# A change to a kernel

A Trainium2 kernel in raw Bass. Each change is traced through the code before it is run; then its result is given, and at the end why.

## The inputs

From the reference program:

~~~python
D_MODEL = 1024
BATCH = 1
SEQ = 512
DEPTH = 2
HEAD_DIM = 64
D_FF = 2816
D_PLE = 256
ATTN_Q_HEADS = 8
ATTN_KV_HEADS = 2
ATTN_GROUP = ATTN_Q_HEADS // ATTN_KV_HEADS
WINDOW = 128
ROPE_THETA = 500000.0
ROPE_DIM = HEAD_DIM // 4
MLSTM_HEADS = 4
MLSTM_CHUNK = 64
MLSTM_CONV = 4
GATE_CAP = 15.0
RWKV_HEADS = 4
RWKV_W_RANK = 64
RWKV_A_RANK = 64
RWKV_G_RANK = 128
RWKV_GN_EPS = 64e-5
NORM_EPS = 1e-6
NEG_INF = -1e30
ATTN_W = ATTN_Q_HEADS * HEAD_DIM
KV_W = ATTN_KV_HEADS * HEAD_DIM
MLSTM_W = MLSTM_HEADS * HEAD_DIM
RWKV_W = RWKV_HEADS * HEAD_DIM
D_MIX = ATTN_W + MLSTM_W + RWKV_W
ATTN_COLS = ATTN_W + 2 * KV_W
MLSTM_COLS = 4 * MLSTM_W + 2 * MLSTM_HEADS
RWKV_COLS = 3 * RWKV_W + RWKV_W_RANK + RWKV_A_RANK + RWKV_G_RANK
D_IN = ATTN_COLS + MLSTM_COLS + RWKV_COLS
DEPTH_2 = 1
N_HEADS_A = 8
N_KV_A = 2
GQA_GROUP = N_HEADS_A // N_KV_A
N_HEADS_B = 8
WIDTH_A = N_HEADS_A * HEAD_DIM
WIDTH_B = N_HEADS_B * HEAD_DIM
KV_WIDTH_A = N_KV_A * HEAD_DIM
CONV_WIDTH = 3
def setup_inputs(seed=0):
    out = dict(first_inputs(seed))
    for name, value in second_inputs(seed + 1).items():
        if name != "x":
            out[name + "_2"] = value
    return out
def setup_inputs(seed=0):
    import zlib
    import numpy as np
    out = dict(_drawn_inputs(seed))
    spreads = {}
    factors = {'attn_sinks': 6.024,
     'mlstm_i_bias': 8.0,
     'rwkv_k_k': 7.556,
     'rwkv_ln_b': 5.182,
     'ln_ffn2_post': 2.792,
     'ln_ple_pre': 3.942,
     'qa_norm_g_2': 8.0,
     'ka_norm_g_2': 8.0,
     'qb_norm_g_2': 6.523,
     'kb_norm_g_2': 8.0,
     'outa_norm_g_2': 4.639,
     'outb_norm_g_2': 4.156,
     'norm2_g_2': 3.239,
     'conv_b_2': 8.0}
    for name, (base, spread) in spreads.items():
        noise = np.random.default_rng([zlib.crc32(name.encode()), seed]).standard_normal(out[name].shape)
        drawn = base * np.exp(spread * noise) if base else spread * noise
        out[name] = __import__('jax').numpy.asarray(drawn.astype(out[name].dtype))
    for name, factor in factors.items():
        out[name] = (out[name] * factor).astype(out[name].dtype)
    return out
~~~

## The kernel

This version passes the check below. Parts that the changes do not touch are left out, as marked.

~~~python
from contextlib import ExitStack
import numpy as np
import concourse.bass as bass
from concourse import mybir
F32 = mybir.dt.float32
I32 = mybir.dt.int32
F32R = mybir.dt.float32r
ACT = mybir.ActivationFunctionType
ALU = mybir.AluOpType
AX = mybir.AxisListType.X
P = 128
S = 512
D = 1024
# ... lines 14 to 17 left out
DH = 64
NT = S // P
# ... lines 20 to 23 left out
CHUNK = 64
# ... lines 25 to 28 left out
MIX_TILES, KEPT_TILES = 23, 18
PLE = 256
VEC = {}
# ... lines 32 to 46 left out
MATS = ("ident", "ones", "halves", "swap", "strict_low", "strict_up", "incl_up", "causal")
# ... lines 48 to 54 left out
    def sb(self, name, shape, dt=F32):
        return self.ctx.enter_context(self.nc.sbuf_tensor(f"{self.name}_{name}", shape, dt))
    def keep_slot(self, slot):
        at = self.c.space_at + slot * 2 * D * 4
        self.sb(f"until_slot{slot}", [P, (at - self.nc.sbuf_base) // 4 + 2 * D])
    def sem(self, name):
        s = self.sem_ctx.enter_context(self.nc.semaphore(f"{self.name}_{name}"))
        self.sems.append(s)
        return s
# ... lines 64 to 83 left out
        self.eng, self.sem, self.n = eng, sem, 0
# ... lines 85 to 114 left out
        self.n, self.slot, self.after, self.src = n, slot, after, src
# ... lines 116 to 161 left out
def products_down(nc, c, bank, n, x_hi, x_lo, first, final, halves=(0, 1)):
    W = c.W
    for i, (x, part) in enumerate(((x_hi, W.hi(n)), (x_hi, W.lo(n)), (x_lo, W.hi(n)))):
        for half in halves:
# ... lines 166 to 171 left out
    def __init__(self, c, t, post, half=False, bank=lambda n: 2 * n):
        self.c, self.t, self.post, self.half, self.bank = c, t, post, half, bank
# ... lines 174 to 241 left out
    def __init__(self, c, turn, srcs, slots, order, segments, before=None):
        self.c, self.turn, self.order, self.segments, self.before = c, turn, order, segments, before
# ... lines 244 to 273 left out
        self.c, self.d0, self.rows = c, len(c.W.units), len(srcs)
# ... lines 275 to 533 left out
        at = VEC["conv"] + 4 * (3 - back) + n - MQ_T
# ... lines 535 to 543 left out
        c, bank = self.c, self.c.ps[:, self.bank(n), :]
# ... lines 545 to 604 left out
        c, bank = self.c, self.c.ps[:, self.bank(n), :]
# ... lines 606 to 791 left out
AK_T, AQ_T, AV_T, R_T, MV_T, GATE_T, MQ_T, MO_T = 0, 1, 5, 6, 14, 16, 17, 21
# ... lines 793 to 795 left out
HEADS, GROUP, WIN = 8, 4, 128
ROPE_PARTNER = [(i + 8) % 16 + 16 * (i // 16) for i in range(32)]
AXIAL_PARTNER = [(i + 16) % 32 for i in range(32)]
class WindowAttention:
    SCALE = DH ** -0.5
    FIRST_BANK, SCORE_BANK, VALUE_BANK, TURN_BANK = 2, 4, 6, 7
    def __init__(self, st, c, proj, l, window_masks):
        self.st, self.c, self.proj, self.window_masks = st, c, proj, window_masks
# ... lines 804 to 808 left out
        self.k_hi, self.k_lo = st.sb("k_hi", [P, 2, S], F32R), st.sb("k_lo", [P, 2, S], F32R)
        self.q_both = st.sb("q_both", [P, 3, S], F32R)
        self.v_tok = st.sb("v_tok", [P, NT, 2, DH + 1])
        self.sinks = st.sb("sinks", [P, HEADS])
        self.top, self.neg_top = st.sb("top", [P, 2, NT]), st.sb("neg_top", [P, 2, NT], F32R)
        self.diag = st.sb("diag", [P, NT, P], F32R)
        self.sink_exp, self.share = st.sb("sink_exp", [P, 2, NT, 1]), st.sb("share", [P, 2, NT, 1])
        self.probs = st.sb("probs", [P, NT, 2 * WIN])
        self.o_tok = st.sb("o_tok", [P, NT, 2, DH])
        self.loaded, self.consts, self.ones_set = st.sem("loaded"), st.sem("consts"), st.sem("ones_set")
        self.sinks_ready, self.turned, self.cos_done = st.sem("sinks_ready"), st.sem("partner_turned"), st.sem("cos_done")
        self.sin_done, self.roped = st.sem("sin_done"), st.sem("roped")
        self.v_turned, self.v_copied = st.sem("v_turned"), st.sem("v_copied")
        self.k_firsts, self.k_ready, self.q_firsts = st.sem("k_firsts"), st.sem("k_ready"), st.sem("q_firsts")
        self.q_ready, self.rough, self.rough_read = st.sem("q_ready"), st.sem("rough"), st.sem("rough_read")
        self.tops, self.diag_ready, self.scored = st.sem("tops"), st.sem("diag_ready"), st.sem("scored")
        self.exps, self.sink_exps, self.pv_done = st.sem("exps"), st.sem("sink_exps"), st.sem("pv_done")
        self.summed, self.inverted, self.normed = st.sem("summed"), st.sem("inverted"), st.sem("normed")
# ... lines 827 to 840 left out
    def rough_scores(self, pe, nc, h):
        c = self.c
        pe.wait_ge(self.q_ready, h + 1)
        if h % GROUP == 0:
            pe.wait_ge(self.k_ready, 2 * (h // GROUP + 1))
        if h == 0:
            pe.wait_ge(self.consts, 3)
        else:
            pe.wait_ge(self.rough_read, h)
        for b in range(2):
            bank = self.FIRST_BANK + b
            mask = self.masks_r[:, 0:2, :] if b == 0 else self.masks_r[:, 1:2, :].to_broadcast([P, 2, 2 * WIN])
            nc.tensor.matmul(c.ps[:, bank, :], self.ident_r[:, :], mask, start=True, stop=False)
            for n in (2 * b, 2 * b + 1):
                at, first = (n % 2) * 2 * WIN, max(n - 1, 0)
                m = nc.tensor.matmul(c.ps[:, bank, at + (first - n + 1) * P:at + 2 * P],
                                     self.q_both[:, h % 3, n * P:(n + 1) * P],
                                     self.k_hi[:, h // GROUP, first * P:(n + 1) * P], start=False, stop=(n % 2 == 1))
        m.then_inc(self.rough, 1)
    def scores(self, pe, nc, h):
        c = self.c
        if h:
            pe.wait_ge(self.exps, 2 * h)
        for b in range(2):
            bank = self.SCORE_BANK + b
            nc.tensor.matmul(c.ps[:, bank, :], self.ident_r[:, :], self.masks_r[:, 2:3, :].to_broadcast([P, 2, 2 * WIN]),
                             start=True, stop=False)
            for j in (2 * b, 2 * b + 1):
                last = min(j + 2, NT)
                o = c.ps[:, bank, (j % 2) * 2 * P:(j % 2) * 2 * P + (last - j) * P]
                for k in (self.k_hi, self.k_lo):
                    nc.tensor.matmul(o, k[:, h // GROUP, j * P:(j + 1) * P], self.q_both[:, h % 3, j * P:last * P],
                                     start=False, stop=False)
                if j == 0:
                    pe.wait_ge(self.diag_ready, h + 1)
                m = nc.tensor.matmul(o, self.ones_r[:, :], self.diag[:, j:last, :], start=False, stop=(j % 2 == 1))
            m.then_inc(self.scored, 1)
# ... lines 878 to 894 left out
            m = nc.tensor.transpose(c.ps[:, self.TURN_BANK, n * P:(n + 1) * P], self.o_tok[:, n, :, :], c.mat["ident"])
# ... lines 896 to 925 left out
        half = self.half_of(h)
        nc.scalar.copy(self.q_both[half, h % 3, :], self.c.proj[half, AQ_T + h // 2, :]).then_inc(self.q_firsts, 1)
    def first_of_k(self, act, nc, g):
        for half in range(2):
# ... lines 930 to 973 left out
    def scalar_end(self, act, nc):
        self.copy_out(act, nc, HEADS // 2 - 1)
# ... lines 976 to 992 left out
        for half in range(2):
# ... lines 994 to 1015 left out
        nc.vector.tensor_tensor(self.diag[:, :, :], c.mat["ident"].unsqueeze(1).to_broadcast([P, NT, P]),
                                self.neg_top[:, h % 2, :].bitcast(F32).unsqueeze(2).to_broadcast([P, NT, P]),
                                ALU.mult).then_inc(self.diag_ready, 1)
# ... lines 1019 to 1062 left out
        self.st, self.c, self.proj, self.attention = st, c, proj, attention
# ... lines 1064 to 1237 left out
M_HEADS = 4
R_HEADS = 4
# ... lines 1240 to 1242 left out
def recurrence_stage(nc, c, l, selectors, loras, chunk_masks, mixout):
    with Stage(nc, c, f"rec{l}") as st:
# ... lines 1245 to 1252 left out
        X = st.sb("x", [P, 2, R_HEADS, 2, DH])
# ... lines 1254 to 1265 left out
        var_root, normed, turned_back = st.sem("var_root"), st.sem("normed"), st.sem("turned_back")
# ... lines 1267 to 1273 left out
        v_tok = st.sb("v_tok", [P, NT, M_HEADS, DH + 1])
# ... lines 1275 to 1278 left out
        v_turned, u_turned, low_turned, max_spread = st.sem("v_turned"), st.sem("u_turned"), st.sem("low_turned"), st.sem("max_spread")
        v_copied, u_copied, floored = st.sem("v_copied"), st.sem("u_copied"), st.sem("floored")
# ... lines 1281 to 1287 left out
        half = lambda i: slice(DH * (i % 2), DH * (i % 2) + DH)
        vcol = lambda name, j: c.vec[:, VEC[name] + j:VEC[name] + j + 1]
        heads = [(h, h // 2, half(h)) for h in range(R_HEADS)]
        SQ_BANK, T_BANK, Y_BANK, SCORE_BANK, MAX_BANK, SUM_BANK = 0, 1, 4, 5, 6, 7
# ... lines 1292 to 1298 left out
        with nc.Block() as block:
# ... lines 1300 to 1479 left out
                def scores(h, s):
                    i, p0 = NT * h + s, DH * (h % 2)
                    if i:
                        pe.wait_ge(weighted, i)
                    else:
                        pe.wait_ge(v_copied, 1)
                    nc.tensor.matmul(c.ps[:, SCORE_BANK, 0:S - s * P], qk[p0:p0 + DH, 2 + h // 2, s * P:(s + 1) * P],
                                     qk[p0:p0 + DH, h // 2, s * P:S], start=True, stop=True).then_inc(s_done, 1)
# ... lines 1488 to 1505 left out
                        m = nc.tensor.transpose(c.ps[:, (MAX_BANK, SUM_BANK)[j], n * P:(n + 1) * P], hid[:, n, 2 * j:2 * j + 2, :], c.mat["ident"])
# ... lines 1507 to 1575 left out
            def _(act):
# ... lines 1577 to 1599 left out
                def widen(n):
                    if n == 1:
                        act.wait_ge(padded, 1)
                    if n >= 4:
                        act.wait_ge(y_done, (n - 4) // 2 + 1)
                    act.wait_ge(state_ready, n + 1)
                    for q in range(2):
                        m = nc.scalar.copy(wide[half(q), n % 4, :, half(q)], state[half(q), n, :, :])
                    m.then_inc(widened, 1)
# ... lines 1609 to 1631 left out
                def head_roots(j):
                    act.wait_ge(h_summed, 2 * (j + 1))
                    nc.scalar.activation(m_root[:, :, 2 * j:2 * j + 2], m_squares[:, :, 2 * j:2 * j + 2], ACT.Sqrt, bias=c.eps[:, 0:1],
                                         scale=1.0 / DH).then_inc(h_rooted, 1)
# ... lines 1636 to 1698 left out
            def _(dve):
# ... lines 1700 to 1794 left out
                def exponent(h, s):
                    i, col = NT * h + s, u_col[:, s, h:h + 1]
                    dve.wait_ge(max_spread, h + 1)
                    dve.wait_ge(u_copied, 1)
                    if i >= 2:
                        dve.wait_ge(weighted, i - 1)
                    nc.vector.tensor_scalar(weight[:, i % 2, 0:S - s * P], c.ps[:, MAX_BANK, s * P:S], col, col,
                                            ALU.max, ALU.subtract).then_inc(below_ready, 1)
# ... lines 1803 to 1826 left out
                def head_norm(j):
# ... lines 1828 to 1913 left out
A_Q, A_K, A_V, B_Q, B_K, B_V = 0, 4, 5, 6, 10, 14
SPAN = 2 * S - P
TOP_ROWS = slice(DH, DH + NT)
def operands_of(h):
    half = lambda i: slice(DH * (i % 2), DH * (i % 2) + DH)
    if h < HEADS:
        g = h // GROUP
        return A_Q + h // 2, half(h), A_K, half(g), g, g
    b = h - HEADS
    return B_Q + b // 2, half(h), B_K + b // 2, half(h), HEADS // GROUP + b, HEADS // GROUP + b
NORM_A = [(A_Q + t, "qa") for t in range(4)] + [(A_K, "ka")]
NORM_B = [tile for t in range(4) for tile in ((B_Q + t, "qb"), (B_K + t, "kb"))]
def widen_head_factors(nc, c, wide, i):
    return nc.scalar.copy(wide[:, i % 2, :, :, :], c.head_inv[:, i, :, :].unsqueeze(3).to_broadcast([P, NT, 2, DH]))
def spread_head_factors(nc, c, bank, wide, i):
# ... lines 1929 to 1942 stand in the diff
        self.cos_done, self.sin_done, self.first_hi = st.sem("cos_done"), st.sem("sin_done"), st.sem("first_hi")
        self.v_turned, self.v_copied, self.ones_set = st.sem("v_turned"), st.sem("v_copied"), st.sem("ones_set")
    def wait_tile(self, eng, n):
        eng.wait_ge(self.c.stored, self.proj.s0 + n + 1)
    def in_order(self, tile):
        return self.NA + (2 * (tile - B_Q) if tile < B_K else 2 * (tile - B_K) + 1)
    def gpsimd(self, pool, nc):
        c = self.c
# ... lines 1951 to 1956 stand in the diff
        for n in range(NT):
            at = (i * NT + n) * 2
            m = nc.tensor.matmul(c.ps[:, self.SUM_BANK, at:at + 2], self.sq[:, count % 2, n * P:(n + 1) * P],
                                 c.mats[:, MATS.index("halves"), 0:P:DH], start=True, stop=True)
        m.then_inc(self.summed, 1)
# ... lines 1962 to 1971 stand in the diff
            self.sums(pe, nc, 2 * n - 8, 2 * n - 8)
# ... lines 1973 to 1975 left out
        if n == 7:
            self.values_back(pe, nc, 0)
        if 8 <= n < 8 + self.NA:
            t = n - 8
            pe.wait_ge(self.widened, t + 1)
            if t >= 2:
                pe.wait_ge(self.normed, t - 1)
            spread_head_factors(nc, c, self.SPREAD_BANKS[t % 2], self.wide, t).then_inc(self.spread, 1)
        if 9 <= n < 17:
# ... lines 1985 to 1997 stand in the diff
            act.wait_ge(self.summed, count - 1)
        self.wait_tile(act, tile)
        nc.scalar.activation(self.sq[:, count % 2, :], c.proj[:, tile, :], ACT.Square).then_inc(self.squared, 1)
    def roots(self, act, nc, first, last):
        act.wait_ge(self.summed, last)
        nc.scalar.activation(self.root[:, first:last, :, :], self.c.ps[:, self.SUM_BANK, first * 2 * NT:last * 2 * NT],
                             ACT.Sqrt, bias=self.c.eps[:, 0:1], scale=1.0 / DH).then_inc(self.rooted, 1)
# ... lines 2005 to 2012 stand in the diff
            self.square(act, nc, 2 * n - 6, 2 * n - 6)
# ... lines 2014 to 2016 left out
        if n == 6:
            self.roots(act, nc, 0, self.NA)
        if 7 <= n < 7 + self.NA:
# ... lines 2020 to 2027 left out
        if n == 8:
            self.copy_values(act, nc, 0)
        if n == 14:
# ... lines 2031 to 2055 stand in the diff
        nc.vector.scalar_tensor_tensor(out=c.proj[:, tile, :], in0=c.proj[:, tile, :],
                                       scalar=c.vec2[:, VEC2[gain]:VEC2[gain] + 1], in1=c.ps[:, self.SPREAD_BANKS[t % 2], :],
                                       op0=ALU.mult, op1=ALU.mult).then_inc(self.normed, 1)
    def rotate(self, dve, nc, t):
        c = self.c
        dve.wait_ge(self.normed, t + 1)
# ... lines 2062 to 2074 left out
    def vector_after(self, dve, nc, n):
        c, NA = self.c, self.NA
        if n == 6:
            dve.wait_ge(self.rooted, 1)
            nc.vector.reciprocal(c.head_inv[:, 0:NA, :, :], self.root[:, 0:NA, :, :]).then_inc(self.inverted, 1)
        if 8 <= n < 8 + NA:
            self.norm(dve, nc, n - 8)
        if 9 <= n < 9 + NA:
            self.rotate(dve, nc, n - 9)
        if n == 15:
            self.first_head_lo(dve, nc)
# ... lines 2086 to 2091 stand in the diff
    def bank(self, n):
        return self.order[n] if n < SLOTS else n % 2
    def before_in_bank(self, n):
        return n - 2 if n >= SLOTS + 2 else None
    def tensor_with(self, pe, nc, head_norm):
# ... lines 2097 to 2099 left out
        head_norm.tensor_end(pe, nc)
    def scalar_with(self, act, nc, head_norm):
        c, W = self.c, self.c.W
        W.hi_to(act, nc, self.u0 + EARLY)
        for n in range(self.tiles):
            act.wait_ge(W.done, self.u0 + n + 1)
            nc.scalar.copy(c.proj[:, n, :], c.ps[:, self.bank(n), :]).then_inc(c.stored, 1)
# ... lines 2107 to 2113 stand in the diff
        for n in range(SLOTS, self.tiles):
            W.lo_to(dve, nc, min(self.u0 + n + 3, self.end()))
            head_norm.vector_after(dve, nc, n)
def full_attention_stage(nc, c, biases, following):
    TOTAL = 2 * HEADS
    with Stage(nc, c, "attn2") as st:
        ident_r = st.sb("ident_r", [P, P], F32R)
        bias = st.sb("bias", [P, 2, SPAN])
        k_hi = [st.sb(f"k_hi{i}", [TOP_ROWS.stop, S], F32R) for i in range(2)]
        st.keep_slot(OPERANDS_AT)
        probs = st.sb("probs", [P, 2, NT, S])
# ... lines 2125 to 2129 left out
        top, neg_top = st.sb("top", [P, 2, NT]), st.sb("neg_top", [P, 2, NT], F32R)
# ... lines 2131 to 2133 left out
        rough, rough_read, tops, tops_turned = st.sem("rough"), st.sem("rough_read"), st.sem("tops"), st.sem("tops_turned")
        tops_ready, ones_set = st.sem("tops_ready"), st.sem("ones_set")
# ... lines 2136 to 2150 stand in the diff
        def last_with_keys(g):
            return max(h for h in range(TOTAL) if operands_of(h)[4] == g)
        def bias_of(parts, h, i):
            return parts[:, (h - HEADS) % 3, (NT - 1 - i) * P:(NT - 1 - i) * P + S]
        with nc.Block() as block:
            @block.sync
            def _(sp):
# ... lines 2158 to 2162 left out
            def _(pool):
                for keys in k_hi:
                    nc.gpsimd.memset(keys[TOP_ROWS, :].bitcast(F32), 1.0).then_inc(ones_set, 1)
                st.zero_stale()
# ... lines 2167 to 2174 stand in the diff
                            pe.wait_ge(consts, 1)
                        if h >= HEADS:
                            pe.wait_ge(bias_hi_ready, h - HEADS + 1)
                    if u >= 2:
                        pe.wait_ge(rough_read, u - 1)
                    m = nc.tensor.matmul(c.ps[:, u % 2, :], q_hi_of(h)[:, i * P:(i + 1) * P], keys,
                                         start=True, stop=(h < HEADS))
                    if h >= HEADS:
                        m = nc.tensor.matmul(c.ps[:, u % 2, :], ident_r[:, :], bias_of(bias_hi, h, i), start=False, stop=True)
                    m.then_inc(rough, 1)
                def scores(h, j):
                    v, g = NT * h + j, operands_of(h)[4]
                    o, keys = c.ps[:, 2 + v % 3, :], slice(j * P, (j + 1) * P)
                    if v >= 3:
                        pe.wait_ge(exps, v - 2)
                    nc.tensor.matmul(o, keys_of(g)[:, keys], q_hi_of(h), start=True, stop=False)
                    if h >= HEADS:
                        if j == 0:
# ... lines 2193 to 2206 stand in the diff
                                        c.mat["ident"]).then_inc(tops_turned, 1)
                def values(h, tiles):
                    v = operands_of(h)[5]
                    pe.wait_ge(exps, NT * (h + 1))
                    if h >= 2:
                        pe.wait_ge(normed, h - 1)
                    for n in tiles:
                        at = n * (DH + 1)
# ... lines 2215 to 2217 left out
                    if n == NT - 1:
                        m.then_inc(pv_done, 1)
                def turn_back(t):
                    pe.wait_ge(normed, 2 * t + 2)
                    if t:
                        pe.wait_ge(out_copied, t)
                    pe.wait_ge(b_normed, min(2 * t + 4, HEADS))
# ... lines 2225 to 2251 stand in the diff
                turn_back(HEADS - 1)
            @block.scalar
            def _(act):
                def widen(b):
                    if b >= 2:
                        act.wait_ge(spread, b - 1)
                    widen_head_factors(nc, c, wide, len(NORM_A) + b).then_inc(widened, 1)
                def copy_out(t):
                    act.wait_ge(transposed, t + 1)
                    nc.scalar.copy(c.y[:, t, :], c.ps[:, 7, :]).then_inc(out_copied, 1)
                def first_parts(h):
                    q, q_rows, k, k_rows, g, _ = operands_of(h)
                    if h >= HEADS:
                        act.wait_ge(b_normed, 2 * ((h - HEADS) // 2) + 2)
                    if h >= 3:
                        act.wait_ge(scored, NT * (h - 2))
                    for half in (slice(0, DH), slice(DH, P)):
                        nc.scalar.copy(q_hi[half, h % 3, :], c.proj[q_rows, q, :]).then_inc(firsts, 1)
                    if new_keys(h) is not None:
                        if g >= 3:
# ... lines 2272 to 2283 stand in the diff
                        first_parts(h + 2)
                    b = h + 2 - HEADS
                    if 0 <= b < HEADS:
                        act.wait_ge(loaded[b % 2], 16 * (b // 2 + 1))
                        if b >= 3:
# ... lines 2289 to 2299 stand in the diff
                        act.wait_ge(out_copied, 2)
                        following.first_hi(act, nc)
                copy_out(HEADS - 1)
# ... lines 2303 to 2322 stand in the diff
                    o = c.ps[:, 5 + h % 2, 0:NT * (DH + 1)].rearrange("p (n d) -> p n d", n=NT)
                    nc.vector.reciprocal(share[:, h % 2, :, :], o[:, :, DH:DH + 1]).then_inc(inverted, 1)
# ... lines 2325 to 2327 left out
                    nc.vector.tensor_tensor(o_tok[:, :, h % 2, :], o[:, :, 0:DH],
                                            share[:, h % 2, :, :].to_broadcast([P, NT, DH]), ALU.mult).then_inc(normed, 1)
                def rests(h):
                    q, q_rows, k, k_rows, g, _ = operands_of(h)
                    dve.wait_ge(firsts, firsts_by(h))
                    nc.vector.tensor_tensor(q_rest[0:DH, h % 3, :], c.proj[q_rows, q, :], q_hi[q_rows, h % 3, :].bitcast(F32),
                                            ALU.subtract).then_inc(operands, 1)
                    if new_keys(h) is not None:
# ... lines 2336 to 2346 stand in the diff
                            maximum(h + 1, i)
                        lowered(h + 1)
                    if h >= 2:
                        normalise(h - 2)
                    if h < HEADS:
                        tile, gain = NORM_B[h]
                        dve.wait_ge(spread, h + 1)
                        nc.vector.scalar_tensor_tensor(out=c.proj[:, tile, :], in0=c.proj[:, tile, :],
                                                       scalar=c.vec2[:, VEC2[gain]:VEC2[gain] + 1], in1=c.ps[:, 7, :],
                                                       op0=ALU.mult, op1=ALU.mult).then_inc(b_normed, 1)
# ... lines 2357 to 2361 left out
                    if 0 <= b < HEADS:
                        dve.wait_ge(bias_hi_ready, b + 1)
                        nc.vector.tensor_tensor(bias_lo[:, b % 3, :], bias[:, b % 2, :], bias_hi[:, b % 3, :].bitcast(F32),
                                                ALU.subtract).then_inc(bias_ready, 1)
# ... lines 2366 to 2370 left out
class SecondOut(MixOut):
# ... lines 2372 to 2388 left out
    def scaled_hi(self, act, nc, k):
        c = self.c
        nc.scalar.activation(self.hi(k), c.y[:, k, :], ACT.Copy,
                             scale=c.vec2[:, VEC2["outa"] + k:VEC2["outa"] + k + 1]).then_inc(c.y_split, 1)
# ... lines 2393 to 2401 left out
    def first_lo(self, dve, nc):
# ... lines 2403 to 2436 left out
    def scalar(self, act, nc):
# ... lines 2438 to 2449 left out
        nc.scalar.activation(c.group_root[:, :], c.ps[:, 7, 0:2 * NT], ACT.Sqrt, bias=c.eps[:, 0:1],
                             scale=2.0 / D).then_inc(c.group_rooted, 1)
# ... lines 2452 to 2490 left out
class ConvFfn(Ffn):
    def tap(self, n, i):
        at = VEC2["conv"] + 4 * n + i
# ... lines 2494 to 2509 left out
    def scalar(self, act, nc):
# ... lines 2511 to 2516 left out
        for n in range(UP):
# ... lines 2518 to 2525 left out
            nc.scalar.activation(c.conv[:, n % 4, :], c.ps[:, self.bank(n), :], ACT.Identity, bias=self.tap(n, 3),
                                 scale=self.tap(n, 1)).then_inc(c.middle, 1)
# ... lines 2528 to 2584 left out
def first_block(nc, c, start, ffn, proj, following, consts):
    with Stage(nc, c, "dense_start") as st:
        attention = WindowAttention(st, c, proj, 0, consts["window_masks"])
        factors = RwkvFactors(st, c, proj, attention, 0, consts["loras"], consts["reset"])
        with nc.Block() as block:
            @block.sync
            def _(sp):
# ... lines 2592 to 2600 left out
            def _(pool):
# ... lines 2602 to 2606 left out
            def _(pe):
# ... lines 2608 to 2615 left out
            def _(act):
# ... lines 2617 to 2624 left out
            def _(dve):
# ... lines 2626 to 2631 left out
def middle_block(nc, c, name, mixout, ffn2, ple, ffn1, proj, following, table=None, layer=0, consts=None):
    with Stage(nc, c, name) as st:
        after_ple = ffn1 or proj
        if ffn1 is None:
            head_norm = HeadNorm(st, c, proj)
# ... lines 2637 to 2639 left out
        with nc.Block() as block:
            @block.sync
            def _(sp):
# ... lines 2643 to 2659 left out
            def _(pool):
# ... lines 2661 to 2667 left out
            def _(pe):
# ... lines 2669 to 2684 left out
            def _(act):
# ... lines 2686 to 2698 left out
            def _(dve):
# ... lines 2700 to 2711 left out
def last_block(nc, c, out2, conv, out):
    with Stage(nc, c, "dense_end") as st:
# ... lines 2714 to 2717 left out
        with nc.Block() as block:
            @block.sync
            def _(sp):
# ... lines 2721 to 2724 left out
            def _(pool):
                st.zero_stale()
            @block.tensor
            def _(pe):
# ... lines 2729 to 2734 left out
            def _(act):
# ... lines 2736 to 2738 left out
            def _(dve):
# ... lines 2740 to 2743 left out
def place(nc, c, ctx):
    def sb(name, shape, dt=F32):
        return ctx.enter_context(nc.sbuf_tensor(name, shape, dt))
    c.ps = ctx.enter_context(nc.psum_tensor("ps", [P, 8, S], F32))
    c.x = sb("x", [P, NT, D])
    c.mats = sb("mats", [P, len(MATS), P])
    c.mat = {m: c.mats[:, i, :] for i, m in enumerate(MATS)}
    c.vecs, c.vec2 = sb("vecs", [P, DEPTH, NVEC]), sb("vec_2", [P, NVEC2])
    c.eps, c.half_pi, c.freq = sb("eps", [P, 3]), sb("half_pi", [P, 1]), sb("freq", [P, 1])
# ... lines 2753 to 2759 left out
    c.proj = sb("proj", [P, KEPT_TILES + 8, S])
    def at(name, shape, offset, dt=F32):
        return nc.alloc_sbuf_tensor_at(name, shape, dt, offset=base + offset)
# ... lines 2763 to 2768 stand in the diff
    c.squares = at("y_squares", [P, KD, S], H_AT)
    c.y_early = [at(f"y_early{k}", [P, 2, S], offset, F32R) for k, offset in enumerate((SPACE_AT, TEMPS - 4096))]
    c.y = at("y", [P, KD, S], TEMPS)
    c.soft, c.gates = c.y[0:4, 4:6, :], c.y[0:4, 6:8, :]
    c.yg, c.hn = at("y_gained", [P, D], TEMPS), at("h_tokens", [P, D], TEMPS + 4096)
    c.pos_i = at("pos_i", [P, S], TEMPS, I32)
    c.s, c.p = at("act_s", [P, 2, S], TEMPS + 8192), at("act_p", [P, 2, S], TEMPS + 12288)
# ... lines 2776 to 2782 left out
    def sem(name):
        s = ctx.enter_context(nc.semaphore(f"dense_{name}"))
        held.append(s)
        return s
# ... lines 2787 to 2803 left out
        sem, held = signals(nc, c, ctx)
# ... lines 2805 to 2807 left out
        ffn1, proj, mixout, ffn2, ple = [], [], [], [], []
# ... lines 2809 to 2820 left out
        c.v_tok = spare[:, 0:ends[0]].rearrange("p (n h d) -> p n h d", n=NT, h=2 + HEADS)
# ... lines 2822 to 2842 left out
def rows(w):
# ... lines 2844 to 2954 left out
~~~

## The check

Each version is built for the chip and then run in the instruction-level simulator with its race detector on. The run must end, and the outputs must be finite and agree with the reference within bounds. A version can fail by a data race, a semaphore race, a deadlock, NaN or inf, wrong values, a read of memory that it has not written, or a refusal by the build. The simulator fills memory that was never written with NaN and refuses most reads of bytes that still belong to an earlier tile.

## Change 1, to the kernel above

~~~diff
--- before.py
+++ after.py
@@ -1929,14 +1929,29 @@
     for n in range(NT):
         m = nc.tensor.transpose(c.ps[:, bank, n * P:(n + 1) * P], wide[:, i % 2, n, :, :], c.mat["ident"])
     return m
+def write_top_rows(nc, c, rows, bank):
+    return nc.vector.tensor_tensor(rows.rearrange("p (n q) -> p n q", n=NT),
+                                   c.ps[0:NT, bank, S - P:S].unsqueeze(1).to_broadcast([NT, NT, P]),
+                                   c.mats[0:NT, MATS.index("ident"), 0:NT].unsqueeze(2).to_broadcast([NT, NT, P]), ALU.mult)
+def values_to_tokens(nc, c, bank, tile):
+    for n in range(NT):
+        m = nc.tensor.transpose(c.ps[:, bank, n * P:(n + 1) * P], c.proj[:, tile, n * P:(n + 1) * P], c.mat["ident"])
+    return m
+def copy_token_values(nc, c, bank, j):
+    return nc.scalar.copy(c.v_tok[:, :, 2 * j:2 * j + 2, 0:DH],
+                          c.ps[:, bank, :].rearrange("p (n h d) -> p n h d", n=NT, h=2))
 class HeadNorm:
-    SUM_BANK, SPREAD_BANKS, VALUE_BANKS = 4, (2, 3), (5, 2, 3, 6, 7)
+    SUM_BANK, SPREAD_BANKS, VALUE_BANKS = 4, (2, 3), (5, 5, 4)
+    ROUGH_BANKS, TOP_BANK = (2, 3, 6, 7), 7
     TILES, NA = NORM_A + NORM_B, len(NORM_A)
     def __init__(self, st, c, proj):
         self.c, self.proj = c, proj
         self.sq, self.root = st.sb("sq", [P, 2, S]), st.sb("root", [P, len(self.TILES), NT, 2])
         self.turned_sin, self.rotated = st.sb("turned_sin", [P, 2, S]), st.sb("rotated", [P, 2, S])
         self.wide = st.sb("wide", [P, 2, NT, 2, DH])
+        self.top, self.neg_top, self.unread = st.sb("top", [P, NT]), st.sb("neg_top", [P, NT]), st.sb("unread", [P, 1])
+        self.first_lo, self.rough, self.tops_found = st.sem("first_lo"), st.sem("rough"), st.sem("tops_found")
+        self.tops_low, self.tops_turned = st.sem("tops_low"), st.sem("tops_turned")
         self.squared, self.summed, self.rooted = st.sem("squared"), st.sem("summed"), st.sem("rooted")
         self.inverted, self.widened, self.spread = st.sem("inverted"), st.sem("widened"), st.sem("spread")
         self.normed, self.turned, self.roped = st.sem("normed"), st.sem("turned"), st.sem("roped")
@@ -1951,6 +1966,8 @@
         pool.wait_ge(c.W.done, self.proj.u0 + EARLY)
         nc.gpsimd.memset(c.v_tok[:, :, :, DH:DH + 1], 1.0).then_inc(self.ones_set, 1)
         pool.wait_ge(self.ones_set, 1)
+        nc.gpsimd.memset(c.first_k_hi[TOP_ROWS, :].bitcast(F32), 1.0).then_inc(self.ones_set, 1)
+        pool.wait_ge(self.ones_set, 2)
     def sums(self, pe, nc, i, count):
         c = self.c
         pe.wait_ge(self.squared, count + 1)
@@ -1962,10 +1979,7 @@
     def values_back(self, pe, nc, j):
         c, tile = self.c, A_V if j == 0 else B_V + j - 1
         self.wait_tile(pe, tile)
-        for n in range(NT):
-            m = nc.tensor.transpose(c.ps[:, self.VALUE_BANKS[j], n * P:(n + 1) * P], c.proj[:, tile, n * P:(n + 1) * P],
-                                    c.mat["ident"])
-        m.then_inc(self.v_turned, 1)
+        values_to_tokens(nc, c, self.VALUE_BANKS[j], tile).then_inc(self.v_turned, 1)
     def tensor_after(self, pe, nc, n):
         c = self.c
         if n in (4, 5):
@@ -1985,13 +1999,20 @@
             if n == 9:
                 pe.wait_ge(self.rooted, 1)
             self.sums(pe, nc, self.in_order(n - 3), n - 4)
-        if n >= 16:
-            if n == 16:
-                pe.wait_ge(self.normed, self.NA)
-            self.values_back(pe, nc, n - 15)
+        if n == 16:
+            pe.wait_ge(self.normed, self.NA)
+            pe.wait_ge(self.first_lo, 2)
+            for i, bank in enumerate(self.ROUGH_BANKS):
+                nc.tensor.matmul(c.ps[:, bank, :], c.first_q[:, 0, i * P:(i + 1) * P], c.first_k[:, :], start=True,
+                                 stop=True).then_inc(self.rough, 1)
+            pe.wait_ge(self.v_copied, 1)
+            self.values_back(pe, nc, 1)
+            pe.wait_ge(self.rooted, 2)
+            self.values_back(pe, nc, 2)
     def tensor_end(self, pe, nc):
-        self.values_back(pe, nc, 3)
-        self.values_back(pe, nc, 4)
+        pe.wait_ge(self.tops_low, 1)
+        nc.tensor.transpose(self.c.ps[0:NT, self.TOP_BANK, S - P:S], self.neg_top[:, :],
+                            self.c.mat["ident"]).then_inc(self.tops_turned, 1)
     def square(self, act, nc, tile, count):
         c = self.c
         if count >= 2:
@@ -2005,8 +2026,7 @@
     def copy_values(self, act, nc, j):
         c = self.c
         act.wait_ge(self.v_turned, j + 1)
-        nc.scalar.copy(c.v_tok[:, :, 2 * j:2 * j + 2, 0:DH],
-                       c.ps[:, self.VALUE_BANKS[j], :].rearrange("p (n h d) -> p n h d", n=NT, h=2)).then_inc(self.v_copied, 1)
+        copy_token_values(nc, c, self.VALUE_BANKS[j], j).then_inc(self.v_copied, 1)
     def scalar_after(self, act, nc, n):
         c = self.c
         if n in (3, 4):
@@ -2031,25 +2051,34 @@
             self.first_head_hi(act, nc)
         if n == 16:
             self.roots(act, nc, self.NA, len(self.TILES))
-        if n == 17:
+            nc.scalar.activation(self.unread[:, :], c.eps[:, 0:1], ACT.Exp)
             self.copy_values(act, nc, 1)
-    def scalar_end(self, act, nc):
-        for j in range(2, 5):
-            self.copy_values(act, nc, j)
+            self.copy_values(act, nc, 2)
     def first_head_hi(self, act, nc):
         c, (q, q_rows, k, k_rows, _, _) = self.c, operands_of(0)
         act.wait_ge(self.roped, self.NA)
         for half in (slice(0, DH), slice(DH, P)):
             nc.scalar.copy(c.first_q[half, 0, :], c.proj[q_rows, q, :]).then_inc(self.first_hi, 1)
         nc.scalar.copy(c.first_k[k_rows, :], c.proj[k_rows, k, :]).then_inc(self.first_hi, 1)
+        nc.scalar.copy(c.first_k_hi[0:DH, :], c.proj[k_rows, k, :])
     def first_head_lo(self, dve, nc):
         c, (q, q_rows, k, k_rows, _, _) = self.c, operands_of(0)
         other = slice(DH - k_rows.start, P - k_rows.start)
         dve.wait_ge(self.first_hi, 3)
-        for half in (slice(0, DH), slice(DH, P)):
-            nc.vector.tensor_tensor(c.first_q[half, 1, :], c.proj[q_rows, q, :], c.first_q[q_rows, 0, :].bitcast(F32),
-                                    ALU.subtract)
-        nc.vector.tensor_tensor(c.first_k[other, :], c.proj[k_rows, k, :], c.first_k[k_rows, :].bitcast(F32), ALU.subtract)
+        nc.vector.tensor_tensor(c.first_k[other, :], c.proj[k_rows, k, :], c.first_k[k_rows, :].bitcast(F32),
+                                ALU.subtract).then_inc(self.first_lo, 1)
+        nc.vector.tensor_tensor(c.first_q[0:DH, 1, :], c.proj[q_rows, q, :], c.first_q[q_rows, 0, :].bitcast(F32),
+                                ALU.subtract).then_inc(self.first_lo, 1)
+    def first_tops(self, dve, nc):
+        c = self.c
+        for i, bank in enumerate(self.ROUGH_BANKS):
+            dve.wait_ge(self.rough, i + 1)
+            nc.vector.tensor_reduce(self.top[:, i:i + 1], c.ps[:, bank, :], AX, ALU.max).then_inc(self.tops_found, 1)
+        dve.wait_ge(self.tops_found, NT)
+        nc.vector.tensor_scalar(self.neg_top[:, :], self.top[:, :], -1.0, None, ALU.mult).then_inc(self.tops_low, 1)
+    def first_top_rows(self, dve, nc):
+        dve.wait_ge(self.tops_turned, 1)
+        write_top_rows(nc, self.c, self.c.first_q[TOP_ROWS, 1, :], self.TOP_BANK)
     def norm(self, dve, nc, t):
         c, (tile, gain) = self.c, self.TILES[t]
         dve.wait_ge(self.spread, t + 1)
@@ -2086,6 +2115,9 @@
         if n == 16:
             dve.wait_ge(self.rooted, 2)
             nc.vector.reciprocal(c.head_inv[:, NA:, :, :], self.root[:, NA:, :, :]).then_inc(self.inverted, 1)
+            self.first_tops(dve, nc)
+        if n == 17:
+            self.first_top_rows(dve, nc)
 class SecondProj(Proj):
     def __init__(self, c, turn, w_in, slots, order, segments, before):
         super().__init__(c, turn, w_in, SECOND_TILES, False, slots, order, segments, before)
@@ -2107,7 +2139,6 @@
             if n >= SLOTS:
                 W.hi_to(act, nc, min(self.u0 + n + 3, self.end()))
             head_norm.scalar_after(act, nc, n)
-        head_norm.scalar_end(act, nc)
     def vector_with(self, dve, nc, head_norm):
         W = self.c.W
         W.lo_to(dve, nc, self.u0 + EARLY)
@@ -2136,15 +2167,18 @@
         scored, exps, pv_done, inverted, normed = st.sem("scored"), st.sem("exps"), st.sem("pv_done"), st.sem("inverted"), st.sem("normed")
         transposed, out_copied = st.sem("transposed"), st.sem("out_copied")
         widened, spread, b_normed = st.sem("widened"), st.sem("spread"), st.sem("b_normed")
+        late_turned, late_copied = st.sem("late_turned"), st.sem("late_copied")
+        LATE_VALUES = {2: 3, 4: 4}
         q_hi, q_rest, k_both = (st.sb(n, [P, 3, S], F32R) for n in ("q_hi", "q_rest", "k_both"))
         q_hi_of = lambda h: q_hi[:, h % 3, :] if h else c.first_q[:, 0, :]
         q_rest_of = lambda h: q_rest[:, h % 3, :] if h else c.first_q[:, 1, :]
         keys_of = lambda g: k_both[:, g % 3, :] if g else c.first_k[:, :]
+        k_hi_of = lambda g: k_hi[g % 3] if g else c.first_k_hi
         firsts, operands = st.sem("first_parts"), st.sem("operands")
         def new_keys(h):
             return operands_of(h)[4] if h == 0 or operands_of(h)[4] != operands_of(h - 1)[4] else None
         def firsts_by(h):
-            return 2 * h + 2 * operands_of(h)[4] + 1
+            return 2 * h + 2 * operands_of(h)[4]
         def operands_by(h):
             return h + operands_of(h)[4]
         max_bank = lambda h: 5 + (h - 1) % 2
@@ -2167,8 +2201,10 @@
             @block.tensor
             def _(pe):
                 def rough_scores(h, i):
-                    u, keys = NT * h + i, keys_of(operands_of(h)[4])
-                    if i == 0 and h:
+                    u, keys = NT * (h - 1) + i, keys_of(operands_of(h)[4])
+                    if i == 0 and h == 1:
+                        pe.wait_ge(firsts, firsts_by(h))
+                    elif i == 0:
                         pe.wait_ge(operands, operands_by(h))
                     if i == 0:
                         if h == HEADS:
@@ -2193,14 +2229,15 @@
                             pe.wait_ge(bias_ready, h - HEADS + 1)
                         nc.tensor.matmul(o, ident_r[:, :], bias_of(bias_hi, h, j), start=False, stop=False)
                         nc.tensor.matmul(o, ident_r[:, :], bias_of(bias_lo, h, j), start=False, stop=False)
-                    if j == 0:
-                        pe.wait_ge(tops_ready, h + 1)
-                        if h == 0:
+                    if j == 0 and h:
+                        pe.wait_ge(tops_ready, h)
+                        if h == 1:
+                            pe.wait_ge(operands, operands_by(h))
                             pe.wait_ge(ones_set, 3)
-                    nc.tensor.matmul(o, k_hi[g % 3][:, keys], q_rest_of(h)[0:TOP_ROWS.stop, :], start=False,
+                    nc.tensor.matmul(o, k_hi_of(g)[:, keys], q_rest_of(h)[0:TOP_ROWS.stop, :], start=False,
                                      stop=True).then_inc(scored, 1)
                 def turn_tops(h):
-                    pe.wait_ge(tops, h + 1)
+                    pe.wait_ge(tops, h)
                     if h >= 3:
                         pe.wait_ge(normed, h - 2)
                     nc.tensor.transpose(c.ps[0:NT, max_bank(h), S - P:S], neg_top[:, h % 2, :].bitcast(F32),
@@ -2225,27 +2262,40 @@
                     for n in range(NT):
                         m = nc.tensor.transpose(c.ps[:, 7, n * P:(n + 1) * P], o_tok[:, n, :, :], c.mat["ident"])
                     m.then_inc(transposed, 1)
-                for i in range(NT):
-                    rough_scores(0, i)
-                turn_tops(0)
+                def late_values(h):
+                    pe.wait_ge(b_normed, h + 1)
+                    values_to_tokens(nc, c, 7, B_V + LATE_VALUES[h] - 1).then_inc(late_turned, 1)
+                scores(0, 0)
+                scores(0, 1)
+                scores(0, 2)
+                rough_scores(1, 0)
+                rough_scores(1, 1)
+                scores(0, 3)
+                rough_scores(1, 2)
+                rough_scores(1, 3)
                 for h in range(TOTAL):
+                    for i in range(NT):
+                        if 0 < h and h + 1 < TOTAL:
+                            rough_scores(h + 1, i)
+                        if h:
+                            scores(h, i)
                     if h < HEADS:
                         if h >= 4:
                             pe.wait_ge(out_copied, (h - 2) // 2)
                         if h:
                             pe.wait_ge(b_normed, h)
+                        if h - 1 in LATE_VALUES:
+                            pe.wait_ge(late_copied, h // 2)
                         pe.wait_ge(widened, h + 1)
                         spread_head_factors(nc, c, 7, wide, len(NORM_A) + h).then_inc(spread, 1)
-                    for i in range(NT):
-                        if h + 1 < TOTAL:
-                            rough_scores(h + 1, i)
-                        scores(h, i)
                     if h:
                         values(h - 1, range(NT // 2))
                     if h + 1 < TOTAL:
                         turn_tops(h + 1)
                     if h:
                         values(h - 1, range(NT // 2, NT))
+                    if h in LATE_VALUES:
+                        late_values(h)
                     if h >= 3 and h % 2:
                         turn_back((h - 3) // 2)
                 values(TOTAL - 1, range(NT))
@@ -2272,12 +2322,21 @@
                             act.wait_ge(scored, NT * (last_with_keys(g - 3) + 1))
                         nc.scalar.copy(k_both[k_rows, g % 3, :], c.proj[k_rows, k, :]).then_inc(firsts, 1)
                         nc.scalar.copy(k_hi[g % 3][0:DH, :], c.proj[k_rows, k, :]).then_inc(firsts, 1)
-                _, _, k, k_rows, _, _ = operands_of(0)
-                nc.scalar.copy(k_hi[0][0:DH, :], c.proj[k_rows, k, :]).then_inc(firsts, 1)
+                def exponent(h, j):
+                    act.wait_ge(scored, NT * h + j + 1)
+                    if h >= 2:
+                        act.wait_ge(pv_done, h - 1)
+                    nc.scalar.activation(probs[:, h % 2, j, :], c.ps[:, 2 + (NT * h + j) % 3, :], ACT.Exp,
+                                         scale=DH ** -0.5).then_inc(exps, 1)
                 first_parts(1)
+                for j in range(NT - 1):
+                    exponent(0, j)
                 widen(0)
+                exponent(0, NT - 1)
+                widen(1)
+                first_parts(2)
                 nc.scalar.copy(ident_r[:, :], c.mat["ident"]).then_inc(consts, 1)
-                for h in range(TOTAL):
+                for h in range(1, TOTAL):
                     if h + 1 < HEADS:
                         widen(h + 1)
                     if h + 2 < TOTAL:
@@ -2289,11 +2348,10 @@
                             act.wait_ge(scored, NT * (HEADS + b - 2))
                         nc.scalar.copy(bias_hi[:, b % 3, :], bias[:, b % 2, :]).then_inc(bias_hi_ready, 1)
                     for j in range(NT):
-                        act.wait_ge(scored, NT * h + j + 1)
-                        if h >= 2:
-                            act.wait_ge(pv_done, h - 1)
-                        nc.scalar.activation(probs[:, h % 2, j, :], c.ps[:, 2 + (NT * h + j) % 3, :], ACT.Exp,
-                                             scale=DH ** -0.5).then_inc(exps, 1)
+                        exponent(h, j)
+                    if h in LATE_VALUES:
+                        act.wait_ge(late_turned, h // 2)
+                        copy_token_values(nc, c, 7, LATE_VALUES[h]).then_inc(late_copied, 1)
                     if h >= 3 and h % 2:
                         copy_out((h - 3) // 2)
                     if h == TOTAL - 3:
@@ -2303,20 +2361,17 @@
             @block.vector
             def _(dve):
                 def maximum(h, i):
-                    u = NT * h + i
+                    u = NT * (h - 1) + i
                     dve.wait_ge(rough, u + 1)
                     nc.vector.tensor_reduce(top[:, h % 2, i:i + 1], c.ps[:, u % 2, :], AX, ALU.max).then_inc(rough_read, 1)
                 def lowered(h):
-                    dve.wait_ge(rough_read, NT * (h + 1))
-                    if h >= 2:
-                        dve.wait_ge(tops_turned, h - 1)
+                    dve.wait_ge(rough_read, NT * h)
+                    if h >= 3:
+                        dve.wait_ge(tops_turned, h - 2)
                     nc.vector.tensor_scalar(neg_top[:, h % 2, :], top[:, h % 2, :], -1.0, None, ALU.mult).then_inc(tops, 1)
                 def top_rows(h):
-                    dve.wait_ge(tops_turned, h + 1)
-                    nc.vector.tensor_tensor(q_rest_of(h)[TOP_ROWS, :].rearrange("p (n q) -> p n q", n=NT),
-                                            c.ps[0:NT, max_bank(h), S - P:S].unsqueeze(1).to_broadcast([NT, NT, P]),
-                                            c.mats[0:NT, MATS.index("ident"), 0:NT].unsqueeze(2).to_broadcast([NT, NT, P]),
-                                            ALU.mult).then_inc(tops_ready, 1)
+                    dve.wait_ge(tops_turned, h)
+                    write_top_rows(nc, c, q_rest_of(h)[TOP_ROWS, :], max_bank(h)).then_inc(tops_ready, 1)
                 def normalise(h):
                     t = h // 2
                     dve.wait_ge(pv_done, h + 1)
@@ -2336,11 +2391,7 @@
                         other = slice(DH - k_rows.start, P - k_rows.start)
                         nc.vector.tensor_tensor(k_both[other, g % 3, :], c.proj[k_rows, k, :],
                                                 k_both[k_rows, g % 3, :].bitcast(F32), ALU.subtract).then_inc(operands, 1)
-                for i in range(NT):
-                    maximum(0, i)
-                lowered(0)
                 rests(1)
-                top_rows(0)
                 for h in range(TOTAL):
                     if h + 1 < TOTAL:
                         for i in range(NT):
@@ -2763,6 +2814,7 @@
     c.space_at = base + SPACE_AT
     c.first_q = nc.alloc_sbuf_tensor_at("first_q", [P, 2, S], F32R, offset=rope_at)
     c.first_k = at("first_k", [P, S], (KEPT_TILES + 7) * S * 4, F32R)
+    c.first_k_hi = at("first_k_hi", [TOP_ROWS.stop, S], (KEPT_TILES + 6) * S * 4, F32R)
     c.gpost, c.gpre = at("gain_post", [P, D], GAINS), at("gain_pre", [P, D], GAINS + 4096)
     c.space = at("w_space", [P, SPACE + 2, 2, D], SPACE_AT, F32R)
     c.h_hi, c.h_lo = at("h_hi", [P, KD, S], H_AT, F32R), at("h_lo", [P, KD, S], H_AT + 16384, F32R)
~~~

### Trace

1. The diff in order.
 - New helpers `write_top_rows`, `values_to_tokens`, `copy_token_values` factor out old bodies.
 - `HeadNorm`: `VALUE_BANKS` becomes (5, 5, 4); new `ROUGH_BANKS` (2, 3, 6, 7), `TOP_BANK` 7, three small tiles and five semaphores.
 - `gpsimd`: sets the ones rows of `first_k_hi`.
 - `tensor_after` n==16 and `tensor_end`: head 0's rough scores, two value turns, top transpose.
 - Scalar: a dummy `Exp`, two value copies at n==16, a copy to `first_k_hi`; `scalar_end` goes.
 - Vector: `first_lo`, `first_tops`, `first_top_rows`.
 - Attention: counts of `firsts`, `rough`, `tops`, `tops_ready` shift by one head; two value tiles turn late in bank 7; the loop is reordered.
 - `place`: `first_k_hi` at proj tile 24.

2. Can PE reach the end of n==16? `normed` 5 comes from vector n=8..12. `first_lo` 2 comes from vector n=15, after `first_hi` 3 from scalar n=14, after `roped` 5 from vector n=9..13. All precede anything that waits on PE's n=16 additions. Vector's `W.lo_to` at n=16 asks for `min(u0+19, end)`, so tile 17's lo parts are issued before `first_tops` blocks. PE's last sum at n=16 has count 12, giving `summed` 13, and comes before the rough matmuls; scalar's `roots` needs 13 and gives `rooted` 2. Then `copy_values(1)` needs `v_turned` 2, which PE gives after `v_copied` 1 from scalar n=8. No cycle arises.

3. Are the four rough banks free? Banks 2 and 3 are the spread banks, freed by `normed` 5. Banks 6 and 7 held only early tiles (`order[n]`, n < SLOTS; later tiles use n % 2). PE's `squared` 13 follows a scalar wait on `stored` for tile 13, so the early copies are finished. Bank 5 is reused after `v_copied` 1. Bank 4 held sums; `rooted` 2 means scalar has read them. Tiles 14 and 15 are waited for through `wait_tile`. The suspected bank overlap does not occur.

4. First-head maxima. Vector reduces banks 2, 3, 6, 7 after `rough` 1..4, waits `tops_found` 4 against its own queue, negates, and increments `tops_low`. `tensor_end` waits `tops_low` 1, hence bank 7's reduction is over, and transposes [128, 4] into `ps[0:4, 7, 384:512]`. Vector n=17 waits `tops_turned` 1 and writes `first_q[64:68, 1]`. The Trainium skill says a same-engine read after write on VectorE needs a semaphore; `tops_found` supplies it. `write_top_rows` has one PSUM input and one SBUF input, within the PSUM page's limit of one tensor input from PSUM.

5. Who writes the bytes that `scores(0, j)` reads? `first_k`: rows 0:64 scalar, 64:128 vector, both before `first_lo` 2. `first_q[:, 0]`: two scalar copies. `first_q[0:64, 1]`: vector; rows 64:68: `first_top_rows`; the slice read is 0:68, so dropping the old second half of the remainder leaves no unwritten row in use. `first_k_hi[0:64]`: the scalar copy at n=14; rows 64:68: the gpsimd memset. `first_top_rows` carries no increment and is Vector's last instruction in the stage, so it relies on the block boundary between the stages. Before the change `first_k`'s low half and `head_inv` were likewise read in the next stage without a semaphore, under a race detector; the boundary therefore orders them.

6. Does tile 24 belong to something else? `c.proj` has 26 tiles; the second projection fills 0..17. `v_tok` takes 4·10·65 = 2600 of the spare's words, that is to spare word 2600 if the spare starts at tile 18; tile 24 starts at word 3072. `head_inv` is 13·4·2 = 104 words, which would end at 2704. The spare's other pieces are on left-out lines and cannot be checked.

7. Shifted counts. `first_parts` runs for h=1 onward with two increments per head and two per new key group: h=4 gives 8+2 = 10 = `2*4+2*1`. `operands_by(1)` = 1 from `rests(1)`. `u = NT*(h-1)+i` appears in both `rough_scores` and `maximum`. `lowered(1)` gives `tops` 1, `turn_tops(1)` waits 1, `top_rows(1)` waits `tops_turned` 1, `scores(1, 0)` waits `tops_ready` 1. For `lowered(3)` slot 1 is reused after `tops_turned` 1. These agree.

8. Attention start. PE issues `scores(0, 0..2)` in banks 2, 3, 4 with no wait, then `rough_scores(1, 0..1)` after `firsts` 2, from scalar's first call. `scores(0, 3)` waits `exps` 1, from `exponent(0, 0)`. Rough (1, 2) waits `rough_read` 1; vector begins with `rests(1)` on `firsts` 2 and then reduces. Scalar's `exponent(0, 3)` needs `scored` 4, already issued. At PE h=0, `widened` 1 exists before that. At h=1, rough (2, 0) needs `operands` 2, hence `firsts` 4, from `first_parts(2)`, which is before the scalar loop. The call to `rests(2)` is on left-out lines; the old counts need it there too.

9. Bank 5/6 conflict: does `values(0)` in bank 5 meet vector's `top_rows(1)` read of bank 5? PE passes `scores(1, 0)` with `tops_ready` 1 first. In general `values(h-1)` follows `tops_ready` h, and `turn_tops(h)` waits `normed` h-2 for h ≥ 3. For h=9, bank 5 was head 6's, and `normed` 7 covers head 6. Ordered.

10. Bank 7 with late values. h=2: spread 3 is read, `b_normed` 3, then the transpose, `late_turned` 1. Scalar copies after `exponent(2, 3)`, `late_copied` 1. PE h=3 waits `late_copied` 3//2 = 1 before spreading. `turn_back(0)` at h=3 waits `b_normed` 4. h=4: spread after `out_copied` 1, late turn after `b_normed` 5; h=5 waits `late_copied` 2. The values are `B_V+2` and `B_V+3`, first used at heads 12 and 14. Their ACT writes touch head columns 6..9 of `v_tok`, while PE reads column 0 or 1 at that time; the bytes differ.

11. End of the loop: h=15 has no rough or `turn_tops`; `scores(15, 3)` has v=63 and waits `exps` 61; `values(15)` and `turn_back(7)` follow. `k_hi[0]` is now first filled at g=3, after head 3's scores, with its ones set before `ones_set` 3. The dummy `Exp` output is never read. SBUF growth is tens of bytes.

12. Weighing: no fault has been found. The riskiest new access is `scores(0, j)` reading `first_k_hi` and `first_q[64:68, 1]` with no semaphore; the stage boundary closes it, with the left-out spare layout as the remaining doubt. A pass is forecast.

Verdict before the run: it passes the check (chance of passing: 80 in 100).

### Result

The version passed the check. It also gave the right result on a Trainium2 chip.

## Why change 1 passed

A near version failed with a data race:

~~~text
RaceCondition: Serialization hazard (Pool instruction with Q7 core 4 writing SBUF partitions 64-79 then Pool instruction with Q7 core 0 writing SBUF partitions 64-79): the earlier instruction is Pool instruction #26 and engine Pool is only synchronized with Pool instructions through #25 when the current instruction issues; two Q7 cores both reading, or both writing, the same 16 SBUF partitions at the same time can corrupt data and hang the Pool engine (seen on trn2 hardware). Make the Pool engine wait for the earlier instruction's completion before it issues the current one.
Earlier instruction:
[cut]
~~~

From that version to this one:

~~~diff
--- before.py
+++ after.py
@@ -1966,4 +1966,5 @@
         pool.wait_ge(c.W.done, self.proj.u0 + EARLY)
         nc.gpsimd.memset(c.v_tok[:, :, :, DH:DH + 1], 1.0).then_inc(self.ones_set, 1)
+        pool.wait_ge(self.ones_set, 1)
         nc.gpsimd.memset(c.first_k_hi[TOP_ROWS, :].bitcast(F32), 1.0).then_inc(self.ones_set, 1)
         pool.wait_ge(self.ones_set, 2)
~~~

The easiest place to break was the pair of Pool memsets in `gpsimd`. The first, `nc.gpsimd.memset(c.v_tok[:, :, :, DH:DH + 1], 1.0)`, covers all 128 partitions, so its cores count from partition 0 and core 4 has partitions 64-79. The added one writes `c.first_k_hi[TOP_ROWS, :]`, rows 64 to 67; its operand starts at 64, so core 0 has partitions 64-79. Two different cores then write the same 16 partitions, though the bytes differ.

The line that keeps it right stands between them: `pool.wait_ge(self.ones_set, 1)`. The first memset increments `ones_set` on completion, so the second issues only after core 4 is done.

The near version lacks just that line. Its message names core 4 writing 64-79, then core 0 writing 64-79, with Pool synchronized only through the instruction before the earlier one; the two memsets are that pair, since the only line that differs is a wait between them.

The rule comes from the message. The GPSIMD page supports the ground for it: consecutive Pool instructions are not a barrier between Q7 cores. The later `pool.wait_ge(self.ones_set, 2)` stands after the second memset and cannot order the pair.

The trace in hindsight. The forecast was right, but the trace missed the place that decides it: step 5 credits rows 64:68 to "the gpsimd memset" and never tests that memset against the one before it on Pool.

Step 12 is false in "The riskiest new access is `scores(0, j)`": the near version's race is between two Pool writes, closed by `pool.wait_ge(self.ones_set, 1)`.

Steps 3, 6 and 8 lean on left-out lines: the bank `order`, the layout of `spare`, and the call to `rests(2)`. Step 5 infers from earlier code that the stage boundary orders the last writes. The pass settles these doubts for the simulator, and the right result on the chip agrees.

The recounted numbers hold: 10 for `firsts_by(4)`, word 2600, tile 24 at word 3072.

To carry over. When a change adds a Pool memset that starts at another partition than a Pool instruction before it, count the Q7 cores from each operand's start and look for a completion wait or an explicit drain between the two wherever different cores both write the same 16 partitions, even if the bytes differ.
